# A change to a kernel

A Trainium2 kernel in Tile for eight cores. Each change is traced through the code before it is run; then its result is given, and at the end why.

## The inputs

From the reference program:

~~~python
D_MODEL = 1024
BATCH = 1
SEQ = 256
DEPTH = 2
D_MIX = D_MODEL
CONV_CH = D_MIX // 2
SGU_CH = D_MIX - CONV_CH
CONV_GROUPS = 8
SGU_HEADS = 4
SGU_HEAD_DIM = SGU_CH // SGU_HEADS
CONV_WIDTH = 31
CHUNK = 128
D_IN = 2 * CONV_CH + 2 * SGU_CH
D_FF = 2816
N_EXPERTS = 8
TOP_K = 2
N_DENSE = (DEPTH + 1) // 2
N_MOE = DEPTH // 2
EPS = 1e-6
DEPTH_2 = 1
N_META = 16
BLOCK = 128
PAD = BLOCK - N_META
HEAD_DIM = 64
SB_HEADS = 8
SB_WIDTH = SB_HEADS * HEAD_DIM
SWA_Q_HEADS = 16
SWA_KV_HEADS = 2
SWA_GROUP = SWA_Q_HEADS // SWA_KV_HEADS
SWA_WIDTH = SWA_Q_HEADS * HEAD_DIM
SWA_KV_WIDTH = SWA_KV_HEADS * HEAD_DIM
WINDOW = 128
ROPE_THETA = 10000.0
RMS_EPS = 1e-6
SPLITS = (SB_WIDTH, SB_WIDTH, SB_WIDTH, SWA_WIDTH, SWA_KV_WIDTH, SWA_KV_WIDTH, SB_WIDTH, SWA_WIDTH, D_MODEL, D_MODEL)
IN_COLS = sum(SPLITS)
_drawn_inputs = setup_float32
def setup_float32(seed=0):
    out = dict(first_inputs(seed))
    for name, value in second_inputs(seed + 1).items():
        if name != "x":
            out[name + "_2"] = value
    return out
def setup_float32(seed=0):
    import zlib
    import numpy as np
    out = dict(_drawn_inputs(seed))
    spreads = {}
    factors = {'conv_nb': 3.478,
     'sgu_nb': 3.863,
     'norm_gain_2': 7.977,
     'attn_sinks_2': 8.0,
     'final_norm_gain_2': 2.707}
    for name, (base, spread) in spreads.items():
        noise = np.random.default_rng([zlib.crc32(name.encode()), seed]).standard_normal(out[name].shape)
        drawn = base * np.exp(spread * noise) if base else spread * noise
        out[name] = __import__('jax').numpy.asarray(drawn.astype(out[name].dtype))
    for name, factor in factors.items():
        out[name] = (out[name] * factor).astype(out[name].dtype)
    return out
def setup_inputs():
    return {k: jnp.asarray(v).astype(jnp.bfloat16) for k, v in setup_float32(0).items()}
~~~

## The kernel

This version passes the check below. Parts that the changes do not touch are left out, as marked.

~~~python
import ml_dtypes
import numpy as np
from concourse import mybir
import concourse.bass as bass
BF = mybir.dt.bfloat16
F16 = mybir.dt.float16
F32 = mybir.dt.float32
I32 = mybir.dt.int32
ALU = mybir.AluOpType
AF = mybir.ActivationFunctionType
AX = mybir.AxisListType
EPS = 1e-6
NC8 = ("core_a", "core_b", "hbm")
def input_shard_spec():
    a = NC8
    return {
        "conv_w": (None, None, None, a),
        "conv_b": (None, a),
        "conv_ng": (None, a),
        "conv_nb": (None, a),
        "sgu_ng": (None, a),
        "sgu_nb": (None, a),
# ... lines 23 to 33 left out
        "norm_final": (a,),
        "w_branch_sb_2": (None, None, a),
        "w_branch_swa_2": (None, None, a),
        "w_out_2": (None, None, a),
        "attn_sinks_2": (None, a),
        "final_norm_gain_2": (a,),
    }
def _tables():
# ... lines 42 to 51 left out
    NEG = -1e30
# ... lines 53 to 64 left out
def kernel(tc, ins, outs):
    nc = tc.nc
    G8 = [list(range(8))]
    V, A, P, T, SY = nc.vector, nc.scalar, nc.gpsimd, nc.tensor, nc.sync
    ET = mybir.EngineType
# ... lines 70 to 75 left out
    with es:
# ... lines 77 to 83 left out
        def psum(shape, dt=F32):
            cnt[0] += 1
            n = 1
            for s in shape[1:]:
                n *= s
            full = pp.tile([128, 512 if dt == F32 else 1024], dt, name=f"ps{cnt[0]}", tag="ps")
            v = full[: shape[0], :n]
            if len(shape) == 3:
                v = v.rearrange("p (a b) -> p a b", a=shape[1])
            return v
        def tmp(shape, dt, tag, bufs=None):
            cnt[0] += 1
            n = 1
            for v_ in shape[1:]:
                n *= v_
            if dt == F32 and 192 <= n <= 280:
                full = tp.tile([128, 280], F32, name=f"{tag}_{cnt[0]}", tag="g", bufs=14)
                v = full[: shape[0], :n]
                return v.rearrange("p (a b) -> p a b", a=shape[1]) if len(shape) == 3 else v
            return tp.tile(list(shape), dt, name=f"{tag}_{cnt[0]}", tag=tag, **({"bufs": bufs} if bufs else {}))
        x_sb = ap.tile([128, 2, 1024], BF, name="x_sb", tag="big4", bufs=1)
        xin = ins["x"][0].rearrange("(s p) f -> p s f", p=128)
        SY.dma_start(out=x_sb[:, 0, :], in_=xin[:, 0, :])
        A.dma_start(out=x_sb[:, 1, :], in_=xin[:, 1, :])
        gmr = cst.tile([8, 128], BF, name="gmr")
        A.dma_start(out=gmr[:], in_=ins["norm_mix"][0].rearrange("(j p) -> j p", j=8))
        pid = SY.partition_id()
        vr = cst.tile([66, 128], BF, name="vr")
        sgw = cst.tile([128, 2, 128], BF, name="sgw")
        c16 = cst.tile([128, 256], F16, name="c16")
        ustr16, uinc16 = c16[:, 0:128], c16[:, 128:256]
        sng = cst.tile([128, 2, 64], BF, name="sng")
        snb = cst.tile([128, 2, 64], BF, name="snb")
        cb = cst.tile([1, 2, 64], BF, name="cb")
        sgb = cst.tile([1, 2, 128], BF, name="sgb")
        vr2 = cst.tile([5, 128], BF, name="vr2")
        ones16 = cst.tile([128, 128], F16, name="ones16")
        onesq = cst.tile([128, 128], BF, name="onesq")
        identbf = cst.tile([128, 128], BF, name="identbf")
        Cs = [ap.tile([128, 288], F16, name=f"C{l}") for l in range(2)]
        with tc.manual_schedule(engines={ET.Pool}):
            P.memset(onesq[:], 1.0)
            P.affine_select(out=identbf[:], in_=onesq[:], pattern=[[-1, 128]], base=0, channel_multiplier=1, compare_op=ALU.is_equal, fill=0.0)
            P.dma_start(out=vr[0:62, 0:64], in_=ins["conv_w"].rearrange("l t o c -> (l t o) c"))
            P.dma_start(out=vr[62:64, 0:64], in_=ins["conv_ng"][:, :])
            P.dma_start(out=vr[64:66, 0:64], in_=ins["conv_nb"][:, :])
            P.memset(ones16[:], 1.0)
            for l in range(2):
                P.memset(Cs[l][:, 0:32], 0.0)
                P.memset(Cs[l][:, 284:288], 0.0)
            P.dma_start(out=cb[:], in_=ins["conv_b"].rearrange("(a l) c -> a l c", a=1))
            P.dma_start(out=sgb[:], in_=ins["sgu_b"].rearrange("l h t -> h l t"))
            P.dma_start(out=sgw[:], in_=ins["sgu_w"].rearrange("l h t s -> t (l h) s"))
        win, wout = [], []
        queue, after = [], [None]
        def ld(out, in_):
            i = SY.dma_start(out=out, in_=in_)
            if after[0] is not None:
                tc.add_manual_dep(i.ins, after[0].ins.name, mybir.DependencyInfo(mybir.DependencyClass.Sync, mybir.DependencyReason.DATA), reason="loads wait for the exchange")
                after[0] = None
            return i
        def pump(n, gate=None):
            after[0] = gate
            for _ in range(n):
                if queue:
                    queue.pop(0)()
            after[0] = None
        def load_mixer(l):
            win_v = ins["w_in"][l].rearrange("(j p) f -> p j f", p=128) if l == 0 else ins["w_in"][l].rearrange("(p j) f -> p j f", j=8)
            w = wp.tile([128, 8, 320], BF, name=f"win{l}", tag=f"win{l}")
            for dst, src in (
# ... lines 155 to 159 left out
            ):
                queue.append(lambda dst=dst, src=src: ld(w[:, :, dst : dst + 64], win_v[:, :, bass.ds(src, 64)]))
            win.append(w)
            o = wp.tile([128, 8, 128], BF, name=f"wout{l}")
            queue.append(lambda: ld(o[:], ins["w_out"][l].rearrange("(p j) f -> p j f", j=8)))
            wout.append(o)
        load_mixer(0)
        pump(5)
        ld(c16[:], cf16[:])
        ld(sng[:], ins["sgu_ng"].rearrange("(a l) c -> a l c", a=1).to_broadcast([128, 2, 64]))
        ld(snb[:], ins["sgu_nb"].rearrange("(a l) c -> a l c", a=1).to_broadcast([128, 2, 64]))
        pump(1)
        xo = ap.tile([128, 2, 128], BF, name="xo")
        ld(xo[:], xin[:, :, bass.ds(pid * 128, 128)])
        ld(vr2[0:2, :], ins["norm_ffn"][:, :])
        ld(vr2[3:4, :], ins["norm_final"][:].rearrange("(a f) -> a f", a=1))
        ld(vr2[2:3, :], ins["norm_mix"][1:2, bass.ds(pid * 128, 128)])
        ld(vr2[4:5, :], ins["norm_gain_2"][0:1, bass.ds(pid * 128, 128)])
        fw = wp.tile([128, 8, 352], BF, name="fwg", tag="shA")
        fu = wp.tile([128, 8, 352], BF, name="fwu", tag="shB")
        for dst, nm in ((fw, "ffn_wg"), (fu, "ffn_wu")):
            for j in (0, 4):
                ld(dst[:, j : j + 4, :], ins[nm][0].rearrange("(p j) f -> p j f", j=8)[:, j : j + 4, :])
        fd = wp.tile([128, 3, 1024], BF, name="fwd", tag="shC")
        for k in range(3):
            n = 128 if k < 2 else 96
            queue.append(lambda k=k, n=n: ld(fd[0:n, k, :], ins["ffn_wd"][0, 128 * k : 128 * k + n, :]))
        load_mixer(1)
        rt = cst.tile([128, 8], BF, name="rt")
        c32 = cst.tile([128, 528], F32, name="c32")
        CS, iota = c32[:, 0:272], c32[:, 272:528]
        queue.append(lambda: (ld(rt[:], ins["moe_router"][0]), ld(iota, cf32[:, 272:528])))
        mt = cst.tile([16, 1024], BF, name="mt")
        gn2 = cst.tile([128, 8], BF, name="gn2")
        snk = cst.tile([128, 2], BF, name="snk")
        fngb = cst.tile([128, 128], BF, name="fngb")
        msk = cst.tile([128, 528], BF, name="msk")
        sbm, sw0, sw1 = msk[:, 0:128], msk[:, 128:272], msk[:, 272:528]
        def load_expert(c):
            c0 = 256 * c
            w = wp.tile([128, 3, 2048], BF, name=f"mw{cnt[0]}_{c}", tag="mw", bufs=6)
# ... lines 201 to 204 left out
            for j in (0, 4):
                for dst, nm in ((wg, "moe_wg"), (wu, "moe_wu")):
                    queue.append(lambda dst=dst, nm=nm, j=j: ld(dst[:, j : j + 4, :], ins[nm][0, 0].rearrange("(j p) f -> p j f", p=128)[:, j : j + 4, c0 : c0 + 256]))
            for k in range(2):
                queue.append(lambda k=k: ld(wd[:, k, :], ins["moe_wd"][0, 0, c0 + 128 * k : c0 + 128 * k + 128, :]))
            return wg, wu, wd, w
        ring = [load_expert(c) for c in range(6)]
        busy = cst.tile([128, 512], BF, name="busy")
        V.memset(busy[:], 0.0)
        mhalf = cst.tile([128, 4], F32, name="mhalf")
        V.memset(mhalf[:], -0.5)
        mean16 = cst.tile([128, 1], F16, name="mean16")
        V.memset(mean16[:], 1.0 / 1024.0)
        ident16 = cst.tile([128, 128], F16, name="ident16")
        ident32 = cst.tile([128, 128], F32, name="ident32")
        def powh(v, shape):
            y = tmp(shape, F32, "nwy", 6)
            P.tensor_tensor(out=y[:], in0=v, in1=mhalf[: shape[0], : shape[1]], op=ALU.pow)
            return y
        def rsqrt(v, shape, scale=1.0):
            t = tmp(shape, F32, "nwa", 6)
            V.tensor_scalar(out=t[:], in0=v, scalar1=scale, scalar2=EPS, op0=ALU.mult, op1=ALU.add)
            return powh(t[:], shape)
        def bcast_rows(r, dst=None):
            ps = psum([128, 256])
            for s in range(2):
                T.matmul(ps[:, 128 * s : 128 * s + 128], lhsT=r[:, s : s + 1].to_broadcast([128, 128]), rhs=ident32[:], start=True, stop=True)
            rb = tmp([128, 256], F32, "rb") if dst is None else dst
            A.copy(out=rb[:], in_=ps)
            return rb
        def warm(n):
            ps = psum([128, 512])
            for _ in range(n):
                T.matmul(ps, lhsT=busy[:, 0:128], rhs=busy[:], start=True, stop=True)
        def send(pairs, name):
            with tc.collective(replica_groups=G8, shared_outs=[d for d, _, _ in pairs], sems=len(pairs)) as cc:
                for (d, s_, kw), sem in zip(pairs, cc.sems):
                    cc.remote_dma_broadcast_einops(d, s_, remote_sem=sem, **kw)
                for (d, _, _), sem in zip(pairs, cc.sems):
                    cc.wait_inc(sem, 16, acquire=[d])
        def AGP(j):
            return dict(repeat="R (a j) t -> S (R a) j t", sizes=dict(j=j))
        ALLP = dict(repeat="R p c -> S p R c")
        dummy = cst.tile([128, 1], F32, name="dummy")
        def table(f):
            A.activation(out=dummy[:], in_=mhalf[:, 0:1], func=f)
        table(AF.Gelu)
        id2 = cst.tile([128, 64], BF, name="id2")
        V.tensor_copy(ident16[:], identbf[:])
        V.tensor_copy(ident32[:], identbf[:])
        V.tensor_tensor(out=id2[:], in0=identbf[:, 0:64], in1=identbf[:, 64:128], op=ALU.add)
        ss0 = tmp([128, 2], F32, "ss0", 1)
        junk = ap.tile([128, 1024], BF, name="junk0", tag="xe", bufs=1)
        junk2 = ap.tile([128, 1024], BF, name="junk1", tag="O16", bufs=1)
# ... lines 259 to 267 left out
        V.scalar_tensor_tensor(out=junk2[:], in0=x_sb[:, 1, :], scalar=1.0, in1=x_sb[:, 1, :], op0=ALU.mult, op1=ALU.mult, accum_out=ss0[:, 1:2])
        gm0f = cst.tile([128, 8], F32, name="gm0f")
        V.tensor_copy(gm0f[:], pgm)
        xg = ap.tile([128, 8, 256], F16, name="xg0", tag="xg", bufs=2)
        va = tmp([128, 2], F32, "va", 1)
        for j in (0, 4, 1, 5, 2, 6, 3, 7):
# ... lines 274 to 277 left out
            if j == 0:
                V.tensor_scalar(out=va[:], in0=ss0[:], scalar1=1 / 1024.0, scalar2=EPS, op0=ALU.mult, op1=ALU.add)
        r = tmp([128, 2], F32, "nwy", 6)
        with tc.manual_schedule(engines={ET.Pool}):
            P.tensor_tensor(out=r[:], in0=va[:], in1=mhalf[:, 0:2], op=ALU.pow)
        cw2 = cst.tile([128, 2, 16], BF, name="cw2")
        V.memset(cw2[64:128], 0.0)
        vc = cst.tile([128, 66], F32, name="vc")
        cng = [vc[0:64, 62:63], vc[0:64, 63:64]]
        cnb = [vc[0:64, 64:65], vc[0:64, 65:66]]
        Dg = [cst.tile([128, 16, 64], BF, name=f"D{l}") for l in range(2)]
        wsT = [cst.tile([128, 128], F16, name=f"wsT{l}") for l in range(2)]
        def prep_taps():
            V.tensor_copy(vr[:, 64:128], vr[:, 0:64])
            pvr = psum([128, 66], BF)
            T.transpose(pvr, vr[:], identbf[0:66, 0:66])
            V.tensor_copy(vc[:], pvr)
            vcl = vc[:, 0:62].rearrange("p (l t) -> p l t", l=2)
            V.tensor_scalar(out=cw2[0:64], in0=vcl[0:64, :, 0:31:2], scalar1=0.5, scalar2=None, op0=ALU.mult)
            V.tensor_scalar(out=cw2[64:128, :, 0:15], in0=vcl[64:128, :, 1:31:2], scalar1=0.5, scalar2=None, op0=ALU.mult)
        def diag(eng, l, i0=0, i1=16):
            eng.tensor_tensor(out=Dg[l][:, i0:i1, :], in0=id2[:].unsqueeze(1).to_broadcast([128, i1 - i0, 64]), in1=cw2[:, l, i0:i1].unsqueeze(2).to_broadcast([128, i1 - i0, 64]), op=ALU.mult)
        xres = ap.tile([128, 256], F32, name="xres0", tag="xres", bufs=2)
        nfc = cst.tile([128, 5], F32, name="nfc")
        nf = [nfc[:, 0:1], nfc[:, 1:2]]
        nm1, nfin, ng2c = nfc[:, 2:3], nfc[:, 3:4], nfc[:, 4:5]
        def prep_res():
            pxo = psum([128, 256], BF)
            for s in range(2):
                T.transpose(pxo[:, 128 * s : 128 * s + 128], xo[:, s, :], identbf[:])
            V.tensor_copy(xres[:], pxo)
            pn = psum([128, 5], BF)
            T.transpose(pn, vr2[:], identbf[0:5, 0:5])
            V.tensor_copy(nfc[:], pn)
        def prep_sgu():
            pw = psum([128, 2, 128], BF)
            for l in range(2):
                T.transpose(pw[:, l, :], sgw[:, l, :], identbf[:])
            for l in range(2):
                V.tensor_tensor(out=wsT[l][:], in0=pw[:, l, :], in1=uinc16, op=ALU.mult)
        def scaled(x, g):
            xg_ = tmp([128, 256], F32, "xrg")
            P.tensor_scalar(out=xg_[:], in0=x[:], scalar1=g, scalar2=None, op0=ALU.mult)
            return xg_
        def mixer(l, xg, get_r, xres, nwarm, nload, jord=range(8), early=None, mid=None, after=None):
            w = win[l]
            jord = list(jord)
            pag = psum([128, 256])
            for j in jord:
# ... lines 327 to 332 left out
            for s in range(2):
                ps = psum([128, 192])
                for j in range(8):
                    T.matmul(ps, lhsT=xg[:, j, 128 * s : 128 * s + 128], rhs=w[:, j, 128:320], start=(j == 0), stop=(j == 7))
                puv.append(ps)
            ag = tmp([128, 256], F32, "ag")
            V.tensor_tensor(out=ag[:], in0=pag, in1=Rb[:], op=ALU.mult)
            sg = tmp([64, 256], F32, "sg")
            A.activation(out=sg[:], in_=ag[64:128, :], func=AF.Tanh, scale=0.5)
            C = Cs[l]
            if l == 0:
                diag(V, 0, 9, 16)
            V.scalar_tensor_tensor(out=C[0:64, 30:286], in0=sg[:], scalar=1.0, in1=ag[0:64, :], op0=ALU.add, op1=ALU.mult)
            V.tensor_copy(C[64:128, 29:285], C[0:64, 30:286])
            if mid:
# ... lines 348 to 387 left out
            ys = ap.tile([64, 256], F16, name=f"ys{l}")
            V.tensor_copy(ys[:], pys)
            yc = ap.tile([64, 256], F16, name=f"yc{l}")
            pump(nload, A.activation(out=yc[:], in_=pn, func=AF.Silu, scale=cng[l], bias=cnb[l]))
            Y = ap.tile([128, 8, 256], F16, name=f"Y{l}", tag="Y", bufs=1)
            send([(Y[64:128], ys[:], AGP(8)), (Y[0:64], yc[:], AGP(8))], f"y{l}")
# ... lines 394 to 400 left out
        def token_sum(ST, n):
            ss = tmp([128, n], F32, f"ssr{n}", 2)
            V.tensor_reduce(out=ss[:], in_=ST[:].rearrange("p r c -> p c r"), axis=AX.X, op=ALU.add)
            return ss
        def residual_gather(ps, x, xrg, gcol, name, nload, nbusy):
            h16 = tmp([128, 256], F16, "h16", 2)
            V.scalar_tensor_tensor(out=h16[:], in0=ps, scalar=gcol, in1=xrg[:], op0=ALU.mult, op1=ALU.add)
            xn = ap.tile([128, 256], F32, name="x" + name, tag="xres", bufs=2)
            V.tensor_tensor(out=xn[:], in0=x[:], in1=ps, op=ALU.add)
            sq = tmp([128, 256], BF, "sq", 2)
            A.activation(out=sq[:], in_=xn[:], func=AF.Square)
# ... lines 412 to 415 left out
            s16 = tmp([128, 2], F32, "s16", 2)
            i = V.tensor_scalar(out=s16[:], in0=pst, scalar1=EPS / 8, scalar2=None, op0=ALU.add)
            pump(nload, i)
            XG = ap.tile([128, 8, 256], F16, name="xg" + name, tag="xg", bufs=2)
            ST = ap.tile([128, 8, 2], F32, name="st" + name, tag="st", bufs=2)
            send([(XG[:], h16[:], AGP(8)), (ST[:], s16[:], ALLP)], name)
            return xn, XG, lambda: powh(token_sum(ST, 2)[:], [128, 2])
        xrg0 = []
        def early0():
            prep_taps()
            diag(P, 0, 0, 9)
        def after0():
            prep_res()
            xrg0.append(scaled(xres, nf[0]))
        po = mixer(0, xg, lambda: r, xres, 8, 3, (0, 4, 1, 5, 2, 6, 3, 7), early0, prep_sgu, after0)
        xm, XG, get_r = residual_gather(po, xres, xrg0[0], nf[0], "f0", 15, 3)
        warm(4)
        f16 = ap.tile([128, 3, 256], F16, name="f16", tag="xe", bufs=1)
# ... lines 434 to 453 left out
        PT = ap.tile([128, 8, 256], F16, name="PT0", tag="big4", bufs=1)
        def fdown(ps, S, t):
            cw = (128, 128, 96)[t]
            T.matmul(ps, lhsT=fd[0:cw, t, 128 * S : 128 * S + 128], rhs=f16[0:cw, t, :], start=(t == 0), stop=(t == 2), skip_group_check=True)
        def fevac(ps, S):
            return (V.tensor_copy if S % 2 else A.copy)(out=PT[:, S, :], in_=ps)
        pds = [psum([128, 256]) for _ in range(4)]
        for t in range(2):
            for S in range(4):
                fdown(pds[S], S, t)
        for S in range(4):
            fdown(pds[S], S, 2)
            fevac(pds[S], S)
        for S in range(4, 8):
            ps = psum([128, 256])
            for t in range(3):
                fdown(ps, S, t)
            i = fevac(ps, S)
        pump(3, i)
        RX = ap.tile([128, 8, 256], F16, name="rx0", tag="RX", bufs=1)
        send([(RX[:], PT[:], dict(rearrange="R p S t -> S p R t"))], "rs0")
        warm(9)
        ps = psum([128, 256])
        for j in range(8):
            T.matmul(ps, lhsT=ident16[:], rhs=RX[:, j, :], start=(j == 0), stop=(j == 7))
        xf, XG, get_r = residual_gather(ps, xm, xmg, nm1, "m1", 13, 6)
        xfg = scaled(xf, nf[1])
        rtg = cst.tile([128, 8], F32, name="rtg")
        V.tensor_scalar(out=rtg[:], in0=rt[:], scalar1=nf[1], scalar2=None, op0=ALU.mult)
        ngc = cst.tile([128, 1], F32, name="ngc")
        V.tensor_tensor(out=ngc[:], in0=nfin, in1=ng2c, op=ALU.mult)
        vpid = V.partition_id()
        oh = cst.tile([128, 8], F32, name="oh")
        V.memset(oh[:], 0.0)
        V.memset(oh[:, bass.ds(vpid, 1)], 1.0)
        warm(5)
        W2A = wp.tile([128, 8, 256], BF, name="W2A", tag="shA")
        W2B = wp.tile([128, 8, 256], BF, name="W2B", tag="shB")
        W2C = wp.tile([128, 8, 256], BF, name="W2C", tag="shC")
        w2v = ins["w_in_2"][0].rearrange("(p j) f -> p j f", j=8)
        quarter = pid // 4
        def ldw2(dst, d0, src, n):
            queue.append(lambda: ld(dst[:, :, d0 : d0 + n], w2v[:, :, bass.ds(src, n)]))
        wtail = wp.tile([128, 2560], BF, name="wtail", tag="win0")
        wbs = wtail[:, 0:512].rearrange("p (j f) -> p j f", j=4)
        wbw = wtail[:, 512:1536].rearrange("p (j f) -> p j f", j=8)
        wo2 = wtail[:, 1536:2560].rearrange("p (j f) -> p j f", j=8)
        def load_second():
            queue.append(lambda: ld(CS, cf32[:, 0:272]))
            queue.append(lambda: (ld(msk[:], cmsk[:]), ld(mt[:], ins["meta_tokens_2"][:, :]), ld(gn2[:], ins["norm_gain_2"][0].rearrange("(p j) -> p j", j=8))))
            queue.append(lambda: (ld(snk[:], ins["attn_sinks_2"][:, :].to_broadcast([128, 2])), ld(fngb[:], ins["final_norm_gain_2"][:].rearrange("(a f) -> a f", a=1).to_broadcast([128, 128]))))
            ldw2(W2A, 0, 512 + pid * 64, 64)
            ldw2(W2A, 64, pid * 64, 64)
            ldw2(W2A, 128, 2560 + quarter * 64, 64)
            ldw2(W2B, 0, 1536 + pid * 128, 64)
            ldw2(W2B, 128, 1600 + pid * 128, 64)
        def load_late():
            ldw2(W2D, 192, 1024 + pid * 64, 64)
            ldw2(W2D, 256, 2688 + quarter * 64, 64)
            ldw2(W2D, 0, 2816 + pid * 64, 64)
            ldw2(W2D, 64, 3328 + pid * 128, 128)
        def load_last():
            ldw2(W2C, 0, 4352 + pid * 128, 128)
            ldw2(W2C, 128, 5376 + pid * 128, 128)
            queue.append(lambda: ld(wbw, ins["w_branch_swa_2"][0].rearrange("(p j) f -> p j f", j=8)))
            queue.append(lambda: ld(wbs, ins["w_branch_sb_2"][0].rearrange("(p j) f -> p j f", j=4)))
            queue.append(lambda: ld(wo2, ins["w_out_2"][0].rearrange("(p j) f -> p j f", j=8)))
        po = mixer(1, XG, get_r, xf, 12, 5)
        W2D = wp.tile([128, 8, 320], BF, name="W2D", tag="win1")
        load_second()
        xm = ap.tile([128, 256], F32, name="xm1", tag="xres", bufs=2)
        V.tensor_tensor(out=xm[:], in0=xf[:], in1=po, op=ALU.add)
        hi = tmp([128, 256], F16, "h16", 2)
        V.scalar_tensor_tensor(out=hi[:], in0=po, scalar=nf[1], in1=xfg[:], op0=ALU.mult, op1=ALU.add)
        sq = tmp([128, 256], BF, "sq", 2)
        A.activation(out=sq[:], in_=xm[:], func=AF.Square)
        warm(2)
        prt = psum([128, 2, 9])
        for s in range(2):
            T.matmul(prt[:, s, 0:8], lhsT=xm[:, 128 * s : 128 * s + 128], rhs=rtg[:], start=True, stop=True)
        for s in range(2):
            T.matmul(prt[:, s, 8:9], lhsT=sq[:, 128 * s : 128 * s + 128], rhs=mean16[:], start=True, stop=True)
        PK = ap.tile([128, 2, 9], F32, name="PK")
        i = V.tensor_copy(PK[:], prt)
        pxt = psum([128, 2, 128], F16)
        for s in range(2):
            T.transpose(pxt[:, s, :], hi[:, 128 * s : 128 * s + 128], ident16[:])
        XP = ap.tile([128, 2, 128], F16, name="XP")
        i = V.tensor_copy(XP[:], pxt)
        pump(len(queue), i)
        XT = ap.tile([128, 8, 2, 128], F16, name="XT", tag="xg", bufs=2)
        PR = ap.tile([128, 8, 18], F32, name="PR")
        send([(PR[:], PK[:].rearrange("p s c -> p (s c)"), ALLP),
              (XT[:].rearrange("p r s f -> p r (s f)"), XP[:].rearrange("p s f -> p (s f)"), ALLP)], "x1")
        warm(5)
        raw = token_sum(PR, 18)[:].rearrange("p (s c) -> p s c", s=2)
        rin = tmp([128, 2], F32, "rin", 1)
        V.tensor_scalar(out=rin[:], in0=raw[:, :, 8], scalar1=1.0, scalar2=EPS, op0=ALU.mult, op1=ALU.add)
        r = powh(rin[:], [128, 2])
        t8 = tmp([128, 2, 8], F32, "t8", 1)
        m8r = tmp([128, 2, 8], F32, "m8r", 1)
        for s in range(2):
            V.scalar_tensor_tensor(out=t8[:, s, :], in0=raw[:, s, 0:8], scalar=1.0, in1=oh[:], op0=ALU.mult, op1=ALU.mult, accum_out=raw[:, s, 8:9])
            V.max(out=m8r[:, s, :], in_=raw[:, s, 0:8])
        mask = tmp([128, 2, 9], F16, "mask", 1)
        V.tensor_tensor(out=mask[:], in0=raw, in1=m8r[:, :, 1:2].to_broadcast([128, 2, 9]), op=ALU.is_ge)
        ppos = psum([128, 3, 9])
        T.matmul(ppos[:, 0, :], lhsT=ustr16, rhs=mask[:, 0, :], start=True, stop=True)
        T.matmul(ppos[:, 1, :], lhsT=ones16[:], rhs=mask[:, 0, :], start=True, stop=False)
        T.matmul(ppos[:, 1, :], lhsT=ustr16, rhs=mask[:, 1, :], start=False, stop=True)
        T.matmul(ppos[:, 2, :], lhsT=ones16[:], rhs=mask[:, 0, :], start=True, stop=False)
        T.matmul(ppos[:, 2, :], lhsT=ones16[:], rhs=mask[:, 1, :], start=False, stop=True)
        mr = tmp([128, 2], F32, "mr", 1)
        V.tensor_tensor(out=mr[:], in0=mask[:, :, 8], in1=r[:], op=ALU.mult)
        pos = ap.tile([128, 2, 9], F32, name="pos")
        gate = ap.tile([128, 2, 9], F32, name="gate")
        K = ap.tile([64, 272], F16, name="Ksb")
        Kw = ap.tile([128, 272], F16, name="Kw")
        VV = ap.tile([128, 3, 128], F16, name="VV")
        def gates():
            lg = tmp([128, 2, 9], F32, "lg", 1)
# ... lines 575 to 577 left out
            sm = tmp([128, 2], F32, "sm", 1)
            V.tensor_tensor(out=sm[:], in0=m8[:, :, 0], in1=m8[:, :, 1], op=ALU.add)
            dl = tmp([128, 2, 9], F32, "dl", 1)
            V.scalar_tensor_tensor(out=dl[:], in0=lg[:], scalar=2.0, in1=sm[:].unsqueeze(2).to_broadcast([128, 2, 9]), op0=ALU.mult, op1=ALU.subtract)
            sgt = tmp([128, 2, 9], F32, "sgt", 1)
            A.activation(out=sgt[:], in_=dl[:], func=AF.Tanh, scale=0.5)
            V.tensor_scalar(out=sgt[:], in0=sgt[:], scalar1=0.5, scalar2=0.5, op0=ALU.mult, op1=ALU.add)
            V.tensor_tensor(out=gate[:], in0=sgt[:], in1=mask[:], op=ALU.mult)
            V.tensor_copy(pos[:], ppos[:, 0:2, :])
            mxc = tmp([128, 1], F32, "mxc", 1)
            V.tensor_reduce(out=mxc[:], in_=ppos[:, 2, 0:8], axis=AX.X, op=ALU.max)
            cnt_i = ap.tile([128, 1], I32, name="cnti")
            V.tensor_copy(cnt_i[:], mxc[:])
            return cnt_i
        idd = cst.tile([128, 2, 64], F16, name="idd")
        def meta_path():
            gn2f = cst.tile([128, 8], F32, name="gn2f")
# ... lines 595 to 598 left out
            mn = ap.tile([128, 1024], F16, name="mnorm", tag="eq", bufs=1)[0:16, :]
# ... lines 600 to 606 left out
            XM = ap.tile([128, 8, 16], F16, name="XM")
            V.tensor_tensor(out=XM[:], in0=pmt, in1=gn2f[:].unsqueeze(2).to_broadcast([128, 8, 16]), op=ALU.mult)
            for w, c in ((W2A, 128), (W2B, 0), (W2B, 128)):
                V.tensor_copy(w[:, :, c + 64 : c + 96], w[:, :, c + 32 : c + 64])
                V.tensor_copy(w[:, :, c + 96 : c + 128], w[:, :, c : c + 32])
            xmeta.append(XM)
            yield
        xmeta = []
        def meta_keys(XM):
            pm = psum([128, 3, 128])
            for j in range(8):
                T.matmul(pm[0:64, 0, 0:16], lhsT=W2A[:, j, 0:64], rhs=XM[:, j, :], start=(j == 0), stop=(j == 7))
            for j in range(8):
                T.matmul(pm[:, 1, 0:16], lhsT=W2A[:, j, 128:256], rhs=XM[:, j, :], start=(j == 0), stop=(j == 7))
            for j in range(8):
                T.matmul(pm[0:16, 2, :], lhsT=XM[:, j, :], rhs=W2D[:, j, 192:320], start=(j == 0), stop=(j == 7))
            return pm
        def meta_rotate(pm):
            t16 = tmp([128, 16], F16, "mt16", 1)
            V.tensor_tensor(out=t16[:], in0=pm[:, 1, 0:16], in1=CS[:, 0:16], op=ALU.mult)
            V.tensor_copy(K[:, 0:16], pm[0:64, 0, 0:16])
            V.tensor_copy(VV[0:16, 0, :], pm[0:16, 2, :])
            pr = psum([128, 16])
            T.matmul(pr, lhsT=idd[:].rearrange("p a b -> p (a b)"), rhs=t16[:], start=True, stop=True)
            V.tensor_copy(Kw[:, 0:16], pr)
        def combine_matrices(base, SR):
            for s in range(2):
                eq = ap.tile([128, 8, 128], F16, name=f"eq{base}{s}", tag="eq", bufs=1)
                V.tensor_tensor(out=eq[:], in0=iota[:, base : base + 128].unsqueeze(1).to_broadcast([128, 8, 128]), in1=pos[:, s, 0:8].unsqueeze(2).to_broadcast([128, 8, 128]), op=ALU.is_equal)
                yield
                P.tensor_tensor(out=eq[:], in0=eq[:], in1=gate[:, s, 0:8].unsqueeze(2).to_broadcast([128, 8, 128]), op=ALU.mult)
                yield
                pS = psum([128, 8, 128], F16)
                for e in range(8):
                    T.transpose(pS[:, e, :], eq[:, e, :], ident16[:])
                V.tensor_copy(SR[:, :, 128 * s : 128 * s + 128], pS)
                yield
        def gather_tokens(base):
            Gt = tmp([128, 2, 128], F16, "Gt", 1)
            for s in range(2):
                V.tensor_scalar(out=Gt[:, s, :], in0=iota[:, base : base + 128], scalar1=ppos[:, s, 8:9] if base == 0 else pos[:, s, 8:9], scalar2=mr[:, s : s + 1], op0=ALU.is_equal, op1=ALU.mult)
            xe = ap.tile([128, 8, 128], F16, name=f"xe{base}", tag="xe", bufs=1)
            for b in range(4):
                ps = psum([128, 2, 128])
                for j in range(2):
                    for s in range(2):
                        T.matmul(ps[:, j, :], lhsT=XT[:, 2 * b + j, s, :], rhs=Gt[:, s, :], start=(s == 0), stop=(s == 1))
                (A.copy if b % 2 == 0 else V.tensor_copy)(out=xe[:, 2 * b : 2 * b + 2, :], in_=ps)
            return xe
        def scatter_send(base, po, tag):
            O16 = ap.tile([128, 8, 128], F16, name=f"O16{base}", tag="O16", bufs=1)
            A.copy(out=O16[:, 0:4, :], in_=po[0].rearrange("p (a b) -> p a b", a=4))
            i = V.tensor_copy(O16[:, 4:8, :], po[1].rearrange("p (a b) -> p a b", a=4))
            if base == 0:
                load_last()
                pump(len(queue), i)
            RE = ap.tile([128, 8, 128], F16, name=f"RE{base}", **tag)
            send([(RE[:], O16[:], dict(rearrange="R p S t -> S p R t"))], f"rs1{base}")
            return RE
        def combine(RE, SR):
            ps = psum([128, 256])
            for e in range(8):
                T.matmul(ps, lhsT=RE[:, e, :], rhs=SR[:, e, :], start=(e == 0), stop=(e == 7))
            return ps
        def chain(*gs):
            for g in gs:
                yield from g
        SR = ap.tile([128, 8, 256], F16, name="SR", tag="big4", bufs=1)
        xe = gather_tokens(0)
        cnt_i = gates()
        side = chain(combine_matrices(0, SR), meta_path())
        po = [psum([128, 512]), psum([128, 512])]
        fe = ap.tile([128, 22, 128], F16, name="fe0", tag="fe", bufs=1)
        pump(len(queue))
        def down(c):
            for i in range(2):
                t = 2 * c + i
                for h in range(2):
                    T.matmul(po[h], lhsT=fe[:, t, :], rhs=ring[c][2][:, i, 512 * h : 512 * h + 512], start=(t == 0), stop=(t == 21), skip_group_check=True)
            if c + 6 < 11:
                ring.append(load_expert(c + 6))
                if c + 6 == 10:
                    load_late()
                pump(len(queue))
        for c in range(11):
            wg, wu = ring[c][0:2]
            pg = psum([128, 2, 128])
            pu = psum([128, 2, 128])
            for (pz, wz) in ((pg, wg), (pu, wu)):
                for i in range(2):
                    for j in range(8):
                        T.matmul(pz[:, i, :], lhsT=wz[:, j, 128 * i : 128 * i + 128], rhs=xe[:, j, :], start=(j == 0), stop=(j == 7))
            if c > 0:
                down(c - 1)
            sg = tmp([128, 2, 128], F32, "msg")
            A.activation(out=sg[:], in_=pg, func=AF.Silu)
            V.tensor_tensor(out=fe[:, 2 * c : 2 * c + 2, :], in0=pu, in1=sg[:], op=ALU.mult)
            next(side, None)
        most = nc.values_load(cnt_i[0:1, 0:1], min_val=0, max_val=256)
        down(10)
        for _ in side:
            pass
        RE = scatter_send(0, po, dict(tag="RX", bufs=1))
        warm(3)
        with tc.If(most > 128):
            SR1 = ap.tile([128, 8, 256], F16, name="SR1", tag="Y", bufs=1)
            for _ in combine_matrices(128, SR1):
                pass
            xe1 = gather_tokens(128)
            po1 = [psum([128, 512]), psum([128, 512])]
            for c in range(11):
                _, _, wd, wfull = load_expert(c)
                pump(6)
                ph = psum([128, 512])
                for j in range(8):
                    T.matmul(ph, lhsT=xe1[:, j, :], rhs=wfull[:, 0:2, 256 * j : 256 * j + 256], start=(j == 0), stop=(j == 7))
                sg = tmp([128, 256], F32, "sg")
                A.activation(out=sg[:], in_=ph[:, 0:256], func=AF.Silu)
                f1 = tmp([128, 256], F16, "h16", 2)
                V.tensor_tensor(out=f1[:], in0=ph[:, 256:512], in1=sg[:], op=ALU.mult)
                pt = psum([128, 2, 128], F16)
                for i in range(2):
                    T.transpose(pt[:, i, :], f1[:, 128 * i : 128 * i + 128], ident16[:])
                ft = tmp([128, 2, 128], F16, "sq", 2)
                V.tensor_copy(ft[:], pt)
                for i in range(2):
                    for h in range(2):
                        T.matmul(po1[h], lhsT=ft[:, i, :], rhs=wd[:, i, 512 * h : 512 * h + 512], start=(c == 0 and i == 0), stop=(c == 10 and i == 1), skip_group_check=True)
            RE1 = scatter_send(128, po1, dict(tag="xg", bufs=2))
            V.tensor_tensor(out=xm[:], in0=xm[:], in1=combine(RE1, SR1), op=ALU.add)
        xmn = scaled(xm, ngc)
        warm(2)
        pacc = combine(RE, SR)
        table(AF.Exp)
        pm = meta_keys(xmeta[0])
        xn16 = tmp([128, 256], F16, "h16", 2)
        V.scalar_tensor_tensor(out=xn16[:], in0=pacc, scalar=ngc[:], in1=xmn[:], op0=ALU.mult, op1=ALU.add)
        x2 = ap.tile([128, 256], F32, name="x2")
        V.tensor_tensor(out=x2[:], in0=xm[:], in1=pacc, op=ALU.add)
        meta_rotate(pm)
        sq1 = tmp([128, 256], BF, "sq", 2)
        A.activation(out=sq1[:], in_=x2[:], func=AF.Square)
        sq2 = tmp([128, 256], BF, "sq", 2)
        A.activation(out=sq2[:], in_=x2[:], func=AF.Square, scale=nfin)
        ps = psum([128, 2, 2])
        for s in range(2):
            for i, sq in enumerate((sq1, sq2)):
                T.matmul(ps[:, s, i : i + 1], lhsT=sq[:, 128 * s : 128 * s + 128], rhs=mean16[:], start=True, stop=True)
        s2p = tmp([128, 2, 2], F32, "s2p", 1)
        V.tensor_scalar(out=s2p[:, 0, :], in0=ps[:, :, 0], scalar1=EPS / 8, scalar2=None, op0=ALU.add)
        V.scalar_tensor_tensor(out=s2p[:, 1, :], in0=s2p[:, 0, :], scalar=EPS, in1=ps[:, :, 1], op0=ALU.mult, op1=ALU.add)
        warm(2)
        XN = ap.tile([128, 8, 256], F16, name="XN", tag="fe", bufs=1)
        ST2 = ap.tile([128, 8, 4], F32, name="ST2")
        send([(XN[:], xn16[:], AGP(8)), (ST2[:], s2p[:].rearrange("p c s -> p (c s)"), ALLP)], "n2")
        xa = ap.tile([128, 256], F32, name="xa")
        A.activation(out=xa[:], in_=x2[:], func=AF.Copy, scale=nfin)
        ss = token_sum(ST2, 4)
        S2 = powh(ss[:, 2:4], [128, 2])
        r1 = powh(ss[:, 0:2], [128, 2])
        def proj(w, c0, n):
            ps = psum([128, 256])
            for j in range(8):
                T.matmul(ps[0:n, :], lhsT=w[:, j, c0 : c0 + n], rhs=XN[:, j, :], start=(j == 0), stop=(j == 7))
            return ps
        SX = tmp([128, 3, 2], F32, "SX", 1)
        for i, c in enumerate((0.125, 0.0625, 0.5)):
            V.tensor_scalar(out=SX[:, i, :], in0=S2[:], scalar1=c, scalar2=None, op0=ALU.mult)
        S8, S16, hS = SX[:, 0, :], SX[:, 1, :], SX[:, 2, :]
        snkf = tmp([128, 2], F32, "snkf", 1)
        P.tensor_copy(snkf[:], snk[:])
        pkw = proj(W2A, 128, 128)
        Sb = bcast_rows(S2, ap.tile([128, 256], F32, name="Sb"))
        tk = tmp([128, 256], F16, "tk", 1)
        V.tensor_tensor(out=tk[:], in0=pkw, in1=CS[:, 16:272], op=ALU.mult)
        tq = ap.tile([128, 2, 256], F16, name="tq")
        pq0 = proj(W2B, 0, 128)
        V.tensor_tensor(out=tq[:, 0, :], in0=pq0, in1=CS[:, 16:272], op=ALU.mult)
        pkr = psum([128, 256])
        T.matmul(pkr, lhsT=idd[:].rearrange("p a b -> p (a b)"), rhs=tk[:], start=True, stop=True)
        V.tensor_tensor(out=Kw[:, 16:272], in0=pkr, in1=Sb[:], op=ALU.mult)
        pq1 = proj(W2B, 128, 128)
        V.tensor_tensor(out=tq[:, 1, :], in0=pq1, in1=CS[:, 16:272], op=ALU.mult)
        pkq = proj(W2A, 0, 128)
        Q = ap.tile([64, 256], F16, name="Qsb")
        A.copy(out=Q[:], in_=pkq[64:128, :])
        V.tensor_tensor(out=K[:, 16:272], in0=pkq[0:64, :], in1=Sb[0:64], op=ALU.mult)
        mx = tmp([128, 2, 2], F32, "mx", 1)
        m_ = tmp([128, 2, 2], F32, "m_", 1)
        nm = tmp([128, 2, 2], F32, "nm", 1)
        sm_ = tmp([128, 2, 2], F32, "sm4", 1)
        skx = tmp([128, 2, 2], F32, "skx", 1)
        sk = tmp([128, 2, 2], F32, "sk", 1)
        psw = []
        for b in range(2):
            n, k0, mk = (144, 0, sw0) if b == 0 else (256, 16, sw1)
            pz = psum([128, 2, 256])
            for h in range(2):
                T.matmul(pz[:, h, 0:n], lhsT=tq[:, h, 128 * b : 128 * b + 128], rhs=Kw[:, k0 : k0 + n], start=True, stop=False)
                T.matmul(pz[:, h, 0:n], lhsT=identbf[:], rhs=mk, start=False, stop=True)
            psw.append(pz)
            V.tensor_reduce(out=mx[:, b, :], in_=pz[:, :, 0:n], axis=AX.X, op=ALU.max)
            V.scalar_tensor_tensor(out=m_[:, b, :], in0=mx[:, b, :], scalar=S8[:, b : b + 1], in1=snkf[:], op0=ALU.mult, op1=ALU.max)
            V.tensor_scalar(out=nm[:, b, :], in0=m_[:, b, :], scalar1=-1.0, scalar2=None, op0=ALU.mult)
        P.tensor_tensor(out=sk[:], in0=snkf[:].unsqueeze(1).to_broadcast([128, 2, 2]), in1=m_[:], op=ALU.subtract)
        pzs = []
        for b in range(2):
# ... lines 814 to 817 left out
            T.matmul(pz[:, 128:n], lhsT=Q[:, 128 * b : 128 * b + 128], rhs=K[:, n - 129 :: -1], start=True, stop=True)
            pzs.append(pz)
        pr, Ws = [], []
        for b in range(2):
            n = 144 if b == 0 else 256
            p16 = tmp([128, 2, 256], F16, "swp16", 2)
            for h in range(2):
                A.activation(out=p16[:, h, 0:n], in_=psw[b][:, h, 0:n], func=AF.Exp, scale=S8[:, b : b + 1], bias=nm[:, b, h : h + 1], accum_out=sm_[:, b, h : h + 1])
            pr.append(p16)
            n = 144 + 128 * b
            bb = tmp([128, 272], F32, "bb", 2)
# ... lines 829 to 833 left out
            W = tmp([128, 272], F16, "Wsb", 2)
            V.tensor_tensor(out=W[:, (n - 1) :: -1] if b else W[:, 143::-1], in0=Sc[:, 0:n], in1=Sc[:, 1 : n + 1], op=ALU.subtract)
            Ws.append(W)
        A.activation(out=skx[:], in_=sk[:], func=AF.Exp)
        pv = psum([128, 2, 128])
# ... lines 839 to 844 left out
        for b in range(2):
# ... lines 846 to 859 left out
            A.copy(out=PTt[:, 1], in_=pt[1])
            pts.append((PTt, ch))
            z_ = ap.tile([128, 192], F32, name=f"sz{b}")
            V.scalar_tensor_tensor(out=z_[:], in0=sg[:], scalar=1.0, in1=pg, op0=ALU.add, op1=ALU.mult)
            sz.append(z_)
        den = tmp([128, 2, 2], F32, "den", 1)
        V.tensor_tensor(out=den[:], in0=sm_[:], in1=skx[:], op=ALU.add)
        rd = tmp([128, 2, 2], F32, "rd", 1)
        V.reciprocal(rd[:], den[:])
        V.tensor_tensor(out=rd[:], in0=rd[:], in1=hS.unsqueeze(2).to_broadcast([128, 2, 2]), op=ALU.mult)
# ... lines 870 to 877 left out
        for b, W in enumerate(Ws):
# ... lines 879 to 883 left out
            WT = tmp([128, 3, 128], F16, "WT", 2)
            A.copy(out=WT[0:16, 0, :], in_=pt[0:16, 0, :])
            A.copy(out=WT[:, 1:nch, :], in_=pt[:, 1:nch, :])
            WTs.append(WT)
        sgs = []
        def merge_gate(i):
            ps = proj(W2C, 128 * i, 128)
            zs = tmp([128, 256], F32, "gs", 2)
            o = ap.tile([128, 256], F32, name=f"sgm{i}")
            sgs.append(o)
            def finish():
                V.tensor_tensor(out=zs[:], in0=ps, in1=Sb[:], op=ALU.mult)
                A.activation(out=o[:], in_=zs[:], func=AF.Tanh, scale=0.5)
            return finish
        ot = ap.tile([128, 2, 192], BF, name="ot")
        osw = ap.tile([128, 256], BF, name="osw")
# ... lines 900 to 912 left out
        osb = ap.tile([64, 256], BF, name="osb")
# ... lines 914 to 920 left out
        OB = ap.tile([128, 4, 256], BF, name="OB", tag="O16", bufs=1)
        OW = ap.tile([128, 8, 256], BF, name="OW", tag="Y", bufs=1)
        send([(OW[:], osw[:], AGP(8)), (OB[:], osb[:], AGP(4))], "o")
        pyw = psum([128, 256])
        for j in range(8):
            T.matmul(pyw, lhsT=wbw[:, j, :], rhs=OW[:, j, :], start=(j == 0), stop=(j == 7))
        t2 = tmp([128, 256], F32, "gs", 2)
        V.scalar_tensor_tensor(out=t2[:], in0=sgs[1][:], scalar=1.0, in1=pyw, op0=ALU.add, op1=ALU.mult)
        pyb = psum([128, 256])
        for j in range(4):
            T.matmul(pyb, lhsT=wbs[:, j, :], rhs=OB[:, j, :], start=(j == 0), stop=(j == 3))
        t1 = tmp([128, 256], F32, "aR", 2)
        V.scalar_tensor_tensor(out=t1[:], in0=sgs[0][:], scalar=1.0, in1=pyb, op0=ALU.add, op1=ALU.mult)
        mg = ap.tile([128, 256], BF, name="mg")
        V.tensor_tensor(out=mg[:], in0=t1[:], in1=t2[:], op=ALU.add)
        MG = ap.tile([128, 8, 256], BF, name="MG", tag="RX", bufs=1)
        send([(MG[:], mg[:], AGP(8))], "mg")
# ... lines 938 to 940 left out
        xtok = ap.tile([128, 2, 128], F32, name="xtok")
# ... lines 942 to 948 left out
        hh = ap.tile([128, 2, 128], F32, name="hh")
        V.scalar_tensor_tensor(out=hh[:], in0=pf, scalar=0.5, in1=xtok[:], op0=ALU.mult, op1=ALU.add)
        sf = ap.tile([128, 2], F32, name="sf")
        fjunk = ap.tile([128, 2, 128], F16, name="fjunk")
        for s in range(2):
            A.activation(out=fjunk[:, s, :], in_=hh[:, s, :], func=AF.Square, scale=0.03125, accum_out=sf[:, s : s + 1])
        hg = ap.tile([128, 2, 128], F16, name="hg")
        V.tensor_tensor(out=hg[:], in0=hh[:], in1=fngb[:].unsqueeze(1).to_broadcast([128, 2, 128]), op=ALU.mult)
        FF = ap.tile([128, 8, 256], F16, name="FF", tag="xg", bufs=2)
        SF = ap.tile([128, 8, 2], F32, name="SF", tag="st", bufs=2)
# ... lines 959 to 961 left out
        ob = ap.tile([128, 2, 1024], BF, name="ob", tag="big4", bufs=1)
# ... lines 963 to 969 left out
~~~

## The check

Each version is built for the chip and then run in the instruction-level simulator with its race detector on. The run must end, and the outputs must be finite and agree with the reference within bounds. A version can fail by a data race, a semaphore race, a deadlock, NaN or inf, wrong values, a read of memory that it has not written, or a refusal by the build. The simulator fills memory that was never written with NaN and refuses most reads of bytes that still belong to an earlier tile. Tile gives a tile its slot at its first write; tiles of one tag take their slots in the order in which the code first writes them, while other ready work may be reordered; a deadlock over slots is found when the kernel is built.

## Change 1, to the kernel above

~~~diff
--- before.py
+++ after.py
@@ -513,10 +513,10 @@
             ldw2(W2D, 0, 2816 + pid * 64, 64)
             ldw2(W2D, 64, 3328 + pid * 128, 128)
         def load_last():
+            queue.append(lambda: ld(wbw, ins["w_branch_swa_2"][0].rearrange("(p j) f -> p j f", j=8)))
+            queue.append(lambda: ld(wbs, ins["w_branch_sb_2"][0].rearrange("(p j) f -> p j f", j=4)))
             ldw2(W2C, 0, 4352 + pid * 128, 128)
             ldw2(W2C, 128, 5376 + pid * 128, 128)
-            queue.append(lambda: ld(wbw, ins["w_branch_swa_2"][0].rearrange("(p j) f -> p j f", j=8)))
-            queue.append(lambda: ld(wbs, ins["w_branch_sb_2"][0].rearrange("(p j) f -> p j f", j=4)))
             queue.append(lambda: ld(wo2, ins["w_out_2"][0].rearrange("(p j) f -> p j f", j=8)))
         po = mixer(1, XG, get_r, xf, 12, 5)
         W2D = wp.tile([128, 8, 320], BF, name="W2D", tag="win1")
@@ -659,7 +659,7 @@
             i = V.tensor_copy(O16[:, 4:8, :], po[1].rearrange("p (a b) -> p a b", a=4))
             if base == 0:
                 load_last()
-                pump(len(queue), i)
+                pump(2, i)
             RE = ap.tile([128, 8, 128], F16, name=f"RE{base}", **tag)
             send([(RE[:], O16[:], dict(rearrange="R p S t -> S p R t"))], f"rs1{base}")
             return RE
@@ -754,7 +754,8 @@
                 T.matmul(ps[:, s, i : i + 1], lhsT=sq[:, 128 * s : 128 * s + 128], rhs=mean16[:], start=True, stop=True)
         s2p = tmp([128, 2, 2], F32, "s2p", 1)
         V.tensor_scalar(out=s2p[:, 0, :], in0=ps[:, :, 0], scalar1=EPS / 8, scalar2=None, op0=ALU.add)
-        V.scalar_tensor_tensor(out=s2p[:, 1, :], in0=s2p[:, 0, :], scalar=EPS, in1=ps[:, :, 1], op0=ALU.mult, op1=ALU.add)
+        i = V.scalar_tensor_tensor(out=s2p[:, 1, :], in0=s2p[:, 0, :], scalar=EPS, in1=ps[:, :, 1], op0=ALU.mult, op1=ALU.add)
+        pump(len(queue), i)
         warm(2)
         XN = ap.tile([128, 8, 256], F16, name="XN", tag="fe", bufs=1)
         ST2 = ap.tile([128, 8, 4], F32, name="ST2")
~~~

### Trace

1. The hunks.
 - `load_last` appends `wbw` and `wbs` (views of `wtail`, tag `win0`) first, then the two `W2C` loads (tag `shC`), then `wo2` (columns 1536:2560 of `wtail`).
 - `scatter_send`, base 0: `pump(len(queue), i)` becomes `pump(2, i)`.
 - After `s2p`: the `scalar_tensor_tensor` is bound to `i`, and `pump(len(queue), i)` is added.
 No shape, bank or tag count changes.

2. Hunk 1. Does the order among the five loads matter? They write disjoint bytes: `wbw` 512:1536, `wbs` 0:512, `wo2` 1536:2560, and `W2C` columns 0:128 and 128:256. `W2C` and `wtail` are alone behind their predecessors in `shC` and `win0`, so swapping which of the two is first written crosses no order within a tag. The reorder alone is harmless.

3. Hunk 2, queue count. Is the queue empty when `load_last` runs? `down(c)` ends with `pump(len(queue))` while `c + 6 < 11`, so c = 0 to 4 each drain it; c = 4 appends expert 10 and `load_late` and drains both. `down(5)` to `down(10)` append nothing. So `load_last` leaves exactly five entries, `pump(2, i)` emits `wbw` and `wbs`, and three stay: `W2C` 0:128, `W2C` 128:256, `wo2`. The gate `after[0]` is taken by the `wbw` load and then cleared.

4. Is the next pop the new one after `s2p`? Between them stands `with tc.If(most > 128):`, whose Python body is always traced. There each trip does `load_expert(c)` and `pump(6)`. The printed loops of `load_expert` append 2 × 2 = 4 loads of `wg`/`wu` and 2 of `wd`, six in all. The printed appends suffice for the count if the four left-out lines there append nothing.
 - c = 0: the queue holds 3 + 6 = 9. `pump(6)` emits `W2C`, `W2C`, `wo2`, then expert 0's `wg` j=0, `wu` j=0, `wg` j=4. Left: `wu` j=4, `wd` k=0, `wd` k=1.
 - c = 5: emits expert 4's last three and expert 5's first three.
 - c = 10: emits expert 9's last three and expert 10's first three. Three are left.

 So the `W2C` and `wo2` loads sit inside the conditional block.

5. Branch not taken. Who then writes `W2C`? `queue.pop(0)` removed its closures while tracing the branch, and the new `pump(len(queue), i)` finds only expert 10's `wu` j=4, `wd` 0 and `wd` 1. No other printed line writes `W2C`. Yet `merge_gate` runs `proj(W2C, 128 * i, 128)`, which reads all eight j blocks. Those bytes were last written, if at all, as `fd`, the earlier tile of `shC`. `wo2` is in the same position over `win0`'s old bytes; its consumer lies in left-out lines. This is a read of bytes that the tile has never written on this run.

6. Branch taken. Does that path survive? At c = 0 the matmul uses `rhs=wfull[:, 0:2, 256 * j : 256 * j + 256]` for j = 0 to 7, while `wu` j=4 has not been issued in program order; dependency tracking follows that order, so the later load becomes a write after the read. The second matmuls read `wd[:, i, ...]`, of which neither half is loaded yet. The freshly taken `mw` slot holds an older expert's bytes there. So the taken path also reads another tile's data, for every c.

7. Could the count select a safe path? `most` is the maximum in `ppos[:, 2, 0:8]`, and the inputs are not fixed on the page. Step 5 covers `most <= 128` and step 6 covers the rest, so the branch need not be known.

8. Could slots form a cycle? Expert tiles in the branch: tile c is first written in trip c and its last load is issued in trip c + 1, before tile c + 1's first. With six `mw` slots, tile c + 6 needs tile c released, whose last accessor came five trips earlier in program order. Expert 10's tile is finished after the branch, but no later `mw` tile is printed. No cycle appears from these lines. Whether the builder objects to a tile begun in a conditional and written after it cannot be settled from the printed code.

9. Hunk 3. The new `i` is a VectorE write of `s2p[:, 1, :]`; the operands are unchanged, with one PSUM input. The manual dependency makes the first of three loads wait for it. `s2p` does not depend on those loads, so no loop closes. These loads write an `mw` tile after its last matmul and supply nothing.

10. Ranking. The certain fault is that the branch's `pump(6)` takes the three deferred loads. Untaken, `proj(W2C, ...)` meets bytes never written under that tile; taken, expert 0's matmul meets unloaded bytes first. Both are the same kind of failure. A build objection to the tile spanning the branch, or NaN noticed first, is the lesser possibility. The forecast is a refused read of unwritten or foreign data.

Verdict before the run: it reads memory that it has not written, or goes out of bounds (chance of passing: 3 in 100).

### Result

The version read memory that it had not written, or went out of bounds.

~~~text
concourse.bass_interp.WorkerFailure: Worker process crashed during simulation: 1 (exit code 1), 2 (exit code 1), 3 (exit code 1), 4 (exit code 1), 5 (exit code 1), 6 (exit code 1), 7 (exit code 1), 8 (exit code 1)
Worker 1 raised RuntimeError: Attempt to read data for sbuf tensor W2C_690 (id: 116) accessed memory that's potentially conflicting with
- fwd_170 (line 183, id: 26)
(The other workers' errors are in this exception's `raised`, and on stderr.)
~~~

## Trying a fix

Steps 4 and 5 found this fault. W2C_690 is the `W2C` tile that `merge_gate` reads, and fwd_170 is `fd`, the earlier tile of tag `shC`. The repair must keep `W2C` and `wo2` out of `queue` until the branch is traced.

~~~diff
--- before.py
+++ after.py
@@ -516,4 +516,5 @@
             queue.append(lambda: ld(wbw, ins["w_branch_swa_2"][0].rearrange("(p j) f -> p j f", j=8)))
             queue.append(lambda: ld(wbs, ins["w_branch_sb_2"][0].rearrange("(p j) f -> p j f", j=4)))
+        def load_final():
             ldw2(W2C, 0, 4352 + pid * 128, 128)
             ldw2(W2C, 128, 5376 + pid * 128, 128)
@@ -756,4 +757,5 @@
         V.tensor_scalar(out=s2p[:, 0, :], in0=ps[:, :, 0], scalar1=EPS / 8, scalar2=None, op0=ALU.add)
         i = V.scalar_tensor_tensor(out=s2p[:, 1, :], in0=s2p[:, 0, :], scalar=EPS, in1=ps[:, :, 1], op0=ALU.mult, op1=ALU.add)
+        load_final()
         pump(len(queue), i)
         warm(2)
~~~

`load_last` now queues two loads and `pump(2, i)` empties the queue. Each `pump(6)` then emits exactly its own expert's six loads, provided the left-out lines of `load_expert` append none. The three deferred loads follow `s2p` unconditionally, before `proj(W2C, ...)`. The new risk is that `pid` addresses are lowered after the conditional, or that a left-out line reads these tiles early. Both seem small, since no slot order changes. Chance of passing: 88 in 100.

The patched version passed the check.

The run confirms that the fault is gone and that lowering the `pid` addresses after the conditional does no harm; the patched version was not run on a chip. The patch cures it: three loads are queued only after the block, and the first of them still carries the added wait for the second write of `s2p`, so nothing of the change is given up. Keeping them out of `queue` was not the only repair: by the code, emptying the queue before the block would also remove the fault, but it would give up the deferral. The count of six loads per expert still rests on the left-out lines of `load_expert`.

## Why change 1 failed

The deciding rule comes from the code: a closure popped while the body of `with tc.If(most > 128):` is traced becomes conditional, even when its data is needed after the join. The kernel before the change was protected by `pump(len(queue), i)` in `scatter_send`, which emptied the queue ahead of the block. A chip skipping the block would compute with old weights, by the code; that was not run.

The trace in hindsight. The forecast was right. Steps 3 to 5 decided it.

Step 2's "The reorder alone is harmless" was not run by itself, but the patched version keeps the reorder and passes.

Step 4 rested on the left-out lines of `load_expert` appending nothing. The message settles what step 7 left open: the skipped path was run, since a taken path would have loaded both halves of `W2C` before this read. The build's possible objection in step 8 did not stop this version. Step 6's second fault, experts read before their loads, was not reached by the failing run; by the code it is absent from the patched version, because the queue is empty when the block begins.

To carry over. When a load queue is only partly drained, follow its leftovers to the next pump in tracing order, and check whether that pump lies inside a conditional block while the data is read after it.
